# A change to a kernel

A Trainium2 kernel in raw Bass. Each change is traced through the code before it is run; then its result is given, and at the end why.

## The inputs

From the reference program:

~~~python
D_MODEL = 1024
BATCH = 1
SEQ = 512
DEPTH = 2
CHUNK = 64
SB_BLOCK = 128
EPS = 1e-6
GLA_HEADS = 4
GLA_HEAD_K = 64
GLA_HEAD_V = 128
GLA_DK = GLA_HEADS * GLA_HEAD_K
GLA_DV = GLA_HEADS * GLA_HEAD_V
GLA_GATE_RANK = 16
GLA_GATE_NORMALIZER = 16.0
SB_HEADS = 8
SB_HEAD_DIM = 64
SB_D = SB_HEADS * SB_HEAD_DIM
MIX_WIDTH = GLA_DV + SB_D
IN_WIDTH = 2 * GLA_DK + 2 * GLA_DV + GLA_GATE_RANK + 3 * SB_D
CONV_WIDTH = 31
D_FF = -(-8 * D_MODEL // (3 * 256)) * 256
N_EVEN = (DEPTH + 1) // 2
N_ODD = DEPTH // 2
N_MIXERS = 2
HEAD_DIM = 64
V_DIM = 2 * HEAD_DIM
N_HEADS = D_MODEL // V_DIM
QK_WIDTH = N_HEADS * 2 * HEAD_DIM
V_WIDTH = N_HEADS * V_DIM
ROT_DIM = HEAD_DIM // 4
ROPE_THETA = 500000.0
Q_BLOCK = 128
CONV_WIDTH_2 = 3
CONV_DIM = D_MODEL
D_FF_2 = 4 * D_MODEL
N_ATTN = (DEPTH + 1) // 2
N_CONV = DEPTH // 2
_drawn_inputs = setup_inputs
def setup_inputs(seed=0):
    out = dict(first_inputs(seed))
    for name, value in second_inputs(seed + 1).items():
        if name != "x":
            out[name + "_2"] = value
    return out
def setup_inputs(seed=0):
    import zlib
    import numpy as np
    out = dict(_drawn_inputs(seed))
    spreads = {}
    factors = {'hy_sb_q_norm': 4.013,
     'hy_sb_k_norm': 4.421,
     'attn_lambda_q2_2': 7.912,
     'attn_lambda_k2_2': 6.676,
     'attn_subln_g_2': 4.758,
     'norm_mixer_post_2': 3.661,
     'norm_mlp_pre_2': 3.684,
     'norm_mlp_post_2': 3.978,
     'attn_lambda_q1_2': 64.0,
     'attn_lambda_k1_2': 8.0}
    for name, (base, spread) in spreads.items():
        noise = np.random.default_rng([zlib.crc32(name.encode()), seed]).standard_normal(out[name].shape)
        drawn = base * np.exp(spread * noise) if base else spread * noise
        out[name] = __import__('jax').numpy.asarray(drawn.astype(out[name].dtype))
    for name, factor in factors.items():
        out[name] = (out[name] * factor).astype(out[name].dtype)
    return out
~~~

## The kernel

This version passes the check below. Parts that the changes do not touch are left out, as marked.

~~~python
from contextlib import ExitStack
import numpy as np
import concourse.bass as bass
from concourse import mybir
F32 = mybir.dt.float32
F32R = mybir.dt.float32r
ACT = mybir.ActivationFunctionType
ALU = mybir.AluOpType
AX = mybir.AxisListType
P = 128
T = 512
D = 1024
KB = D // P
TB = T // P
EPS = 1e-6
NEG = -1e30
LN_EXP = "natural_log_exp_and_others"
# ... lines 18 to 32 stand in the diff
T_PW1 = T_FF0 + 68
T_PW2 = T_PW1 + 16
T_FF1 = T_PW2 + 8
T_DV = T_FF1 + 68
T_DA = T_DV + 8
# ... lines 38 to 42 left out
NT = T_MLP1 + 64
assert T_SB + 8 == T_WO and NT % RING == 0
_cols = {}
# ... lines 46 to 49 left out
    _cols[_name] = _at
    _at += _n
NVEC = _at
# ... lines 53 to 59 left out
NEXACT = 5 * P
class Tile:
    def __init__(self, n, rounds=0):
        self.n, self.rounds = n, rounds
        self.slot = n % RING
    def plus(self, d):
        return Tile(self.n + d, self.rounds)
    @property
    def count(self):
        return self.rounds * RING + (self.n + 1)
# ... lines 70 to 76 stand in the diff
        def sb(name, shape, dt=F32, where=ctx):
            return where.enter_context(nc.sbuf_tensor(name, shape, dt))
        ps = ctx.enter_context(nc.psum_tensor("ps", [P, 8, 512], F32))
# ... lines 80 to 85 stand in the diff
        vec = sb("vec", [P, NVEC])
        const = sb("const", [P, NCONST])
        exact = sb("exact", [P, NEXACT], F32R)
        sq = sb("sq", [P, 2, T])
        acc = sb("acc", [P, T])
        lnb = sb("lnb", [P, T])
        rrow = sb("rrow", [P, T])
# ... lines 93 to 96 left out
        def cst(name, rows=slice(None), cols=None):
            a, n = _consts[name]
            return const[rows, a:a + (cols or n)]
        def cst_r(name):
            a, n = _consts[name]
            return exact[:, a:a + n]
        def col(name, j=0):
            a = _cols[name] + j
            return vec[:, a:a + 1] if isinstance(a, int) else vec[:, bass.ds(a, 1)]
        def block_of(x, q):
            return x[:, q] if isinstance(q, int) else x[:, bass.ds(q, 1)].rearrange("p a t -> p (a t)")
        def arena(**shapes):
            scope = ExitStack()
            with scope:
                return {k: scope.enter_context(nc.sbuf_tensor(k, [P] + list(v[:-1] if v[-1] is F32R else v),
                                                              F32R if v[-1] is F32R else F32))
                        for k, v in shapes.items()}
        A = {}
        hyb = ExitStack()
        with hyb:
            A["sv"] = sb("sv", [P, TB, T], F32, hyb)
            A.update(arena(glr=(T,), wg2=(256,), la=(TB, 256), gk=(TB, 256), gq=(2, T), wgl=(D, F32R),
                           gv=(TB, T), sr=(4, T), gt=(D,), dec=(2, 8), wgr=(D,), wgh=(D, F32R)))
            A.update(arena(_glr=(T,), _wg2=(256,), _la=(TB, 256), _gk=(TB, 256), _gq=(2, T), _wgl=(D,),
                           _gv=(TB, T), _sr=(4, T), _gt=(D,), _dec=(2, 8), S=(8, 2, P)))
            A.update(arena(sraw=(2, T), ssq=(2, T), srr=(2, T), sqn=(2, T), vp=(TB, P), _pad=(256,),
                           sl=(2, 1280), sp=(2, 1280), spl=(2, 1280, F32R)))
# ... lines 124 to 131 stand in the diff
        A.update(arena(m=(KB, T), mr=(2, T), mh=(2, T), cb=(2, T), cc=(2, T), cx=(2, T), uc=(2, T + 2),
                       cy=(2, T)))
        loaded = [sem(f"weight_loaded{s}") for s in range(RING)]
        whi_ready = sem("whi_ready")
        wlo_ready = sem("wlo_ready")
        tile_done = sem("tile_done")
        evac_done = sem("evac_done")
# ... lines 139 to 141 left out
        yh_ready, y_ready = sem("yh_ready"), sem("y_ready")
        sq_ready, acc_ready = sem("sq_ready"), sem("acc_ready")
        sum_ready = sem("sum_ready")
        colsum_ready = sem("colsum_ready")
        ln_ready, rrow_ready, rcol_ready = sem("ln_ready"), sem("rrow_ready"), sem("rcol_ready")
# ... lines 147 to 151 left out
        S = {}
        def s(name):
            if name not in S:
                S[name] = sem(name)
            return S[name]
        for n in ("exact_ready sb_sph sb_spl wglr_in wglr_hi wglr_lo glr_done glr_evac gate_x gate_abs gate_exp gate_ln la_ready suf_ready "
                  "kd_ready kend_ready dec_ready upd_ready state_ready go_ready gsq_ready gsum_ready "
# ... lines 159 to 165 stand in the diff
            s(n)
        for f in (0, 1):
            for n in ("silu", "hid"):
                s(f"ff{f}_{n}")
            s(f"mlp{f}_hid")
        block = ctx.enter_context(nc.Block())
        SUM = {"hyb": 0, "ff0": 1, "pw": 2, "lnvar": 3, "ff1": 4, "da": 5, "da_post": 6, "mlp0": 7, "mlp0_post": 8,
# ... lines 173 to 176 left out
        ACC, at = {}, 0
# ... lines 178 to 186 left out
        def _(sp):
            for name in CREDITED:
                sp.sem_inc(s(name), CREDIT)
            sp.dma_start(vec[:], vecs).then_inc(small_in[0], 16)
            def x_block(k):
                sp.dma_start(h[:, k], x_t[k * P:(k + 1) * P, :]).then_inc(x_in[k], 16)
            def first_tile(j):
                sp.dma_start(raw[:, j], stream[j]).then_inc(loaded[j], 16)
# ... lines 195 to 201 left out
            sp.dma_start(A["wgr"][:], w_glr).then_inc(s("wglr_in"), 16)
            x_block(4)
            x_block(5)
            first_tile(3)
            x_block(6)
# ... lines 207 to 217 stand in the diff
                else:
                    sp.wait_ge(h_added_pool, LAST_POOL.index(k) + 1)
                sp.dma_start(out_t[k * P:(k + 1) * P, :], h[:, k]).then_inc(stored, 16)
            sp.wait_ge(stored, 16 * KB)
        @block.scalar
        def _(act):
            def split_hi(t):
                if t.n + RING >= NT:
                    return
                a = t.plus(RING)
                act.wait_ge(loaded[a.slot], a.loaded)
                act.wait_ge(tile_done, t.count)
                act.activation(whi[:, a.slot], raw[:, a.slot], ACT.Copy).then_inc(whi_ready, 1)
            def square_block(name, k, src):
                if k < 2 and SUM[name]:
                    act.wait_ge(sum_ready, SUM[name])
# ... lines 234 to 236 left out
                act.activation(sq[:, k % 2], src, ACT.Square).then_inc(sq_ready, 1)
            def pre_block(name, k):
                act.activation(xh[:, k], h[:, k], ACT.Copy, scale=col("pre", 8 * PRE[name] + k)).then_inc(xh_ready, 1)
                square_block(name, k, h[:, k])
            def inv_rms(name, n, preload=True, bank=4, out=None):
                if preload:
                    act.preload_act_table_set(LN_EXP)
                act.wait_ge(sum_ready, SUM[name] + 1)
                if SUM[name]:
                    act.wait_ge(rrow_ready, SUM[name])
                act.activation(lnb[:], ps[:, bank], ACT.Ln, scale=1.0 / n, bias=EPS).then_inc(ln_ready, 1)
                act.wait_ge(ln_ready, SUM[name] + 1)
                act.activation(rrow[:] if out is None else out, lnb[:], ACT.Exp, scale=-0.5).then_inc(rrow_ready, 1)
# ... lines 250 to 303 left out
            act.activation(A["dec"][:], ps[:, 6, 0:16].rearrange("p (j n) -> p j n", j=2), ACT.Exp,
                           scale=1.0 / 16).then_inc(s("dec_ready"), 1)
# ... lines 306 to 319 left out
            def gla_rms(hh):
# ... lines 321 to 325 left out
                act.activation(A["S"][:, 2 * hh:2 * hh + 2].rearrange("p a j v -> p (a j v)"), lnb[:], ACT.Exp,
                               scale=-0.5).then_inc(s("grr_ready"), 1)
# ... lines 328 to 332 left out
            def rms_qk(p, c):
# ... lines 334 to 342 left out
                act.activation(A["srr"][:, c], lnb[:], ACT.Exp, scale=-0.5,
                               bias=float(-np.log(8.0)) if c == 0 else 0.0).then_inc(s("sb_rr"), 1)
# ... lines 345 to 397 left out
            def swiglu(f, t0, following):
                name = f"ff{f}"
                inv_rms(name, D)
                def up(g, i):
                    for u in (0, 1):
                        tg = Tile(t0 + 2 * u, g * 6 + i)
                        act.wait_ge(evac_done, tg.count)
                        act.activation(A["ts"][:, u], A["tg"][:, u], ACT.Silu).then_inc(s(name + "_silu"), 1)
                        split_hi(tg)
                        done = g * 8 + i * 2 + (u + 1)
                        act.wait_ge(s(name + "_hid"), done)
                        act.activation(block_of(yh, i * 2 + u), A["th"][:, u],
                                       ACT.Copy).then_inc(yh_ready, 1)
                        split_hi(tg.plus(1))
                with act.Fori(0, 2) as g:
                    with act.Fori(0, 4) as i:
                        up(g, i)
                    for k in range(KB):
                        split_hi(Tile(t0 + 16 + k, g * 6))
                with act.Fori(0, 3) as i:
                    up(2, i)
                for k in range(KB):
# ... lines 420 to 460 stand in the diff
            act.preload_act_table_set(LN_EXP)
            for j in range(3):
                if j == 2:
                    act.wait_ge(s("lam_s"), 1)
                    act.activation(lamt[:, 1], ps[:, 2, 0:2], ACT.Exp).then_inc(s("lam_e"), 1)
# ... lines 466 to 470 left out
            def head_pair(i, before, fill):
                def exps(e, u):
                    n, p, kv = 4 * e + u, u % 2, (u + 1) * P
                    act.wait_ge(s("da_max"), i * 8 + (n + 1))
                    for c in (0, 1):
                        act.activation(A["ex"][:, p, c, 0:kv], ps[:, 2 + 2 * p + c, 0:kv], ACT.Exp,
                                       bias=A["nm"][:, p, c:c + 1], accum_out=A["sm"][:, p, c:c + 1])\
                           .then_inc(s("da_exp"), 1)
                def copy_T(e, u):
                    n, kv, at = 4 * e + u, (u + 1) * P, P * u * (u + 1) // 2
                    act.wait_ge(s("da_T"), i * 8 + (n + 1))
                    act.activation(A["aT"][:, at:at + kv], ps[:, 6, 0:kv], ACT.Copy).then_inc(s("da_aT"), 1)
# ... lines 483 to 565 left out
        def _(dve):
            def split_lo(t):
                if t.n + RING >= NT:
                    return
                a = t.plus(RING)
                dve.wait_ge(whi_ready, a.count)
                dve.tensor_tensor(wlo[:, a.slot], raw[:, a.slot], whi[:, a.slot].bitcast(F32), ALU.subtract)\
                   .then_inc(wlo_ready, 1)
# ... lines 574 to 577 left out
            def scaled(dst, t, bank):
                dve.wait_ge(tile_done, t.count)
                dve.tensor_tensor(dst, ps[:, bank], rrow[:], ALU.mult).then_inc(evac_done, 1)
# ... lines 581 to 678 left out
                        dve.tensor_copy(A["S"][:, n, j], upd).then_inc(s("state_ready"), 1)
                    else:
                        dve.wait_ge(s("state_ready"), 2 * (n - 1) + j + 1)
                        dve.scalar_tensor_tensor(A["S"][:, n, j], A["S"][:, n - 1, j], A["dec"][:, j, n:n + 1], upd,
                                                 ALU.mult, ALU.add).then_inc(s("state_ready"), 1)
# ... lines 684 to 709 left out
                dve.scalar_tensor_tensor(A["sp"][:, hh], flat[:, b * 512:b * 512 + 1280], 0.0, A["sl"][:, hh],
                                         ALU.max, ALU.add).then_inc(s("sb_sp"), 1)
# ... lines 712 to 758 left out
            def swiglu(f, t0, following):
                name = f"ff{f}"
                dve.wait_ge(rrow_ready, SUM[name] + 1)
                def up(g, i):
                    for u in (0, 1):
# ... lines 764 to 768 left out
                        done = g * 8 + i * 2 + (u + 1)
                        dve.wait_ge(s(name + "_silu"), done)
                        dve.wait_ge(evac_done, tu.count)
                        dve.tensor_tensor(A["th"][:, u], A["ts"][:, u], A["tu"][:, u], ALU.mult)\
                           .then_inc(s(name + "_hid"), 1)
                        dve.wait_ge(yh_ready, g * 8 + i * 2 + (yh0 + u + 1))
                        at = bass.ds(i * 2 + u, 1)
                        dve.wait_ge(s(name + "_hid"), done)
                        dve.tensor_tensor(yl[:, at].rearrange("p a t -> p (a t)"), A["th"][:, u],
                                          yh[:, at].rearrange("p a t -> p (a t)").bitcast(F32), ALU.subtract)\
                           .then_inc(y_ready, 1)
# ... lines 780 to 786 left out
                with dve.Fori(0, 3) as i:
                    up(2, i)
                for k in range(KB):
                    add_to_h(Tile(t0 + 60 + k), k, following)
# ... lines 791 to 866 stand in the diff
            for k in range(KB):
                add_to_h(Tile(T_PW2 + k), k, "ff1", "b_pw2")
            swiglu(1, T_FF1, "da")
            a = _cols["lam"]
            dve.tensor_tensor(lamt[:, 0], vec[:, a:a + 4:2], vec[:, a + 1:a + 4:2], ALU.mult).then_inc(s("lam_p"), 1)
# ... lines 872 to 876 left out
            dve.wait_ge(rrow_ready, SUM["da"] + 1)
            dve.wait_ge(rcol_ready, 2)
            for r in range(2):
# ... lines 880 to 882 left out
                dve.wait_ge(tile_done, T_DV + 4 * r + 4)
                for t in range(TB):
                    dve.tensor_scalar(A["dv"][:, t, 512 * r:512 * r + 512], ps[:, 4 * (1 - r) + t], rcol[:, t:t + 1], None,
                                      ALU.mult).then_inc(evac_done, 1)
# ... lines 887 to 901 left out
            def head_pair(i, before, fill):
# ... lines 903 to 907 left out
                def combine(e, u):
                    n, p, kv = 4 * e + u, u % 2, (u + 1) * P
                    done = i * 8 + (n + 1)
# ... lines 911 to 971 left out
            def mlp(f, t0):
# ... lines 973 to 975 left out
                def up(g, i):
                    for j in range(4):
# ... lines 978 to 984 left out
                        done = g * 8 + i * 4 + (j + 1)
                        dve.wait_ge(s(name + "_hid"), done)
                        dve.wait_ge(yh_ready, g * 8 + i * 4 + (yh0 + j + 1))
                        at = bass.ds(i * 4 + j, 1)
# ... lines 989 to 1010 left out
            with dve.Fori(0, 2) as i:
                for u in range(4):
# ... lines 1013 to 1020 left out
                    at = i * 16 + 4 * u
# ... lines 1022 to 1047 left out
        def _(pool):
            def sum_squares(name):
                for k in range(KB - (name in BY_PE)):
                    pool.wait_ge(sq_ready, (SUM[name] - (SUM[name] > 3)) * KB + k + 1)
                    if k == 0:
                        if SUM[name]:
                            pool.wait_ge(sum_ready, SUM[name])
                            pool.wait_ge(acc_ready, ACC[name])
                        pool.tensor_copy(acc[:], sq[:, 0]).then_inc(acc_ready, 1)
                    else:
                        pool.wait_ge(acc_ready, ACC[name] + k)
                        pool.tensor_tensor(acc[:], acc[:], sq[:, k % 2], ALU.add).then_inc(acc_ready, 1)
            for p in range(SB_PAIRS):
                if p == 0:
                    pool.wait_ge(evac_done, T_SB)
# ... lines 1063 to 1065 left out
                for hh in (0, 1):
                    pool.wait_ge(s("sb_sp"), 2 * p + hh + 1)
                    for r in (0, 512, 896, 1024):
                        last = pool.tensor_tensor(A["sp"][:, hh, r:r + P], A["sp"][:, hh, r:r + P], cst("mask_sb"),
                                                  ALU.mult)
# ... lines 1071 to 1095 stand in the diff
                if not isinstance(pair, int) or pair:
                    pool.wait_ge(s("da_o"), pair * 2 + (e - 1) + CREDIT)
                pool.wait_ge(evac_done, T_DA)
                pool.tensor_copy(A["vh"][:, e], A["dv"][:, :, bass.ds(pair * 256 + e * 128, P)])\
                    .then_inc(s("da_vh"), 1)
            def rotated(pair, e, c):
                done = pair * 4 + (2 * e + c + 1)
                if not isinstance(pair, int) or pair:
                    pool.wait_ge(s("da_s"), pair * 8 + (4 * e - 4))
                pool.wait_ge(evac_done, done + T_DA)
                pool.tensor_tensor(A["dq"][:, e, c], A["draw"][:, c], cst("cos"), ALU.mult).then_inc(s("da_rc"), 1)
                pool.wait_ge(s("da_rc"), done)
                pool.wait_ge(s("da_shs"), done)
                pool.tensor_tensor(A["dq"][:, e, c], A["dq"][:, e, c], A["dsh"][:, c], ALU.add)\
                    .then_inc(s("da_qn"), 1)
# ... lines 1111 to 1124 left out
        def _(pe):
# ... lines 1126 to 1131 left out
            def tile(t, bank, hi, lo, ready=None, base=0, blocks=KB, free=None):
                pe.wait_ge(wlo_ready, t.count)
                if free is None:
                    if t.n >= RING:
                        pe.wait_ge(evac_done, t.count - RING)
                else:
                    pe.wait_ge(evac_done, free)
                w_h = whi[:, t.slot].rearrange("p (k n) -> p k n", k=KB)
                w_l = wlo[:, t.slot].rearrange("p (k n) -> p k n", k=KB)
                for k in range(blocks):
                    if ready is not None:
                        pe.wait_ge(ready, base + (k + 1))
                    mm = passes(ps[:, bank], w_h[:, k], w_l[:, k], hi[:, k], lo[:, k], k == 0, k == blocks - 1)
                mm.then_inc(tile_done, 1)
# ... lines 1146 to 1158 left out
            def wide(t, j, rows, cols, bank=0, free=None):
# ... lines 1160 to 1170 left out
                mm.then_inc(tile_done, 1)
            def row_sum(name, bank=4):
                if name in BY_PE:
                    pe.wait_ge(acc_ready, ACC[name] + KB - 1)
                    pe.matmul(ps[:, bank], cst("ones"), acc[:], start=True, stop=False)
                    pe.wait_ge(sq_ready, (SUM[name] - (SUM[name] > 3) + 1) * KB)
# ... lines 1177 to 1180 left out
                mm.then_inc(sum_ready, 1)
            def col_sum(name, bank=5):
                last_by_pe = name in BY_PE
                pe.wait_ge(acc_ready, ACC[name] + (KB - 1 if last_by_pe else ADDS[name]))
                if last_by_pe:
                    pe.wait_ge(sq_ready, (SUM[name] - (SUM[name] > 3) + 1) * KB)
                for tb in range(TB):
                    tok = slice(tb * P, (tb + 1) * P)
                    mm = pe.matmul(ps[:, bank, tb:tb + 1], acc[:, tok], cst("ones", cols=1), start=True,
                                   stop=not last_by_pe)
# ... lines 1191 to 1199 stand in the diff
                pe.wait_ge(wlo_ready, t0.plus(tiles - 1).count)
                pe.wait_ge(evac_done, t0.count - 1)
                w_h = [whi[:, j].rearrange("p (k n) -> p k n", k=KB) for j in range(tiles)]
                w_l = [wlo[:, j].rearrange("p (k n) -> p k n", k=KB) for j in range(tiles)]
                pe.wait_ge(hi_ready, base + 1)
                for j in range(tiles):
                    pe.matmul(ps[:, j], w_h[j][:, 0], hi[:, 0], start=True, stop=False)
                    pe.matmul(ps[:, j], w_l[j][:, 0], hi[:, 0], start=False, stop=False)
                pe.wait_ge(ready, base + 1)
                for j in range(tiles):
                    pe.matmul(ps[:, j], w_h[j][:, 0], lo[:, 0], start=False, stop=False)
                for k in range(1, KB - 1 - tail):
                    pe.wait_ge(ready, base + (k + 1))
                    for j in range(tiles):
                        passes(ps[:, j], w_h[j][:, k], w_l[j][:, k], hi[:, k], lo[:, k], False, False)
                for j in range(tiles):
                    for k in range(KB - 1 - tail, KB):
                        if j == 0:
                            pe.wait_ge(ready, base + (k + 1))
                        mm = passes(ps[:, j], w_h[j][:, k], w_l[j][:, k], hi[:, k], lo[:, k], False, k == KB - 1)
                    mm.then_inc(tile_done, 1)
                    if name and j == 1:
                        row_sum(name)
# ... lines 1223 to 1413 left out
            def swiglu(f, t0, y0):
# ... lines 1415 to 1425 left out
                with pe.Fori(0, 4) as i:
                    up(Tile(t0 + 24, i))
                down(Tile(t0 + 40), y0 + 8)
                with pe.Fori(0, 3) as i:
# ... lines 1430 to 1470 stand in the diff
            for j in range(4):
                if j == 2:
                    pe.wait_ge(evac_done, T_DV)
                    pe.wait_ge(s("lam_p"), 1)
                    pe.matmul(ps[:, 2, 0:2], cst("ones"), lamt[:, 0], start=True, stop=True).then_inc(s("lam_s"), 1)
# ... lines 1476 to 1480 left out
            pe.wait_ge(rrow_ready, SUM["da"] + 1)
# ... lines 1482 to 1485 left out
            def head_pair(i, before, fill):
                def scores(e, blocks):
                    pe.wait_ge(s("da_qn"), i * 4 + (2 * e + 2) + CREDIT)
                    for u in blocks:
                        n, kv = 4 * e + u, (u + 1) * P
                        if n >= 2:
                            pe.wait_ge(s("da_exp"), i * 16 + 2 * (n - 1) + CREDIT)
# ... lines 1493 to 1513 left out
                def values(e, u):
                    n, at = 4 * e + u, P * u * (u + 1) // 2
# ... lines 1516 to 1594 left out
Y0 = {"ff0": 4, "pw": 26, "ff1": 34, "da": 56, "mlp0": 64, "sc": 96, "mlp1": 104}
# ... lines 1596 to 1602 left out
def _stream(a):
# ... lines 1604 to 1615 left out
    def swiglu(f):
        out, at = [], 0
# ... lines 1618 to 1648 left out
def _vectors(a):
    f = np.zeros((P, NVEC), a["x"].dtype)
    def put(name, v, at=0):
# ... lines 1652 to 1668 left out
    put("sbq", np.tile(a["hy_sb_q_norm"][0], 2))
    put("sbk", np.tile(a["hy_sb_k_norm"][0], 2))
    put("subln", a["attn_subln_g_2"][0])
    f[:, _cols["conv_w"]:_cols["conv_w"] + 24] = a["conv_w_2"][0].reshape(3, KB, P).transpose(2, 1, 0).reshape(P, -1)
# ... lines 1673 to 1678 stand in the diff
    def put(name, v):
        at, n = _consts[name]
        f[:, at:at + n] = v
    put("ident", p == c)
    put("ones", 1.0)
# ... lines 1684 to 1700 left out
def kernel(**inputs):
# ... lines 1702 to 1705 left out
    glr = np.concatenate([w_in[:, 1536:1552], np.zeros((D, P - 16), w_in.dtype)], axis=1)
    arrays = {
        "x_t": np.ascontiguousarray(a["x"][0].T),
        "stream": _stream(a),
        "w_glr": np.ascontiguousarray(_narrow(glr, 0, 0)),
# ... lines 1711 to 1716 stand in the diff
    out_t = nc.dram_tensor("out_t", (D, T), F32, kind="ExternalOutput").ap()
    build(nc, *args, out_t)
    got = run_bass_kernel_spmd(nc, [arrays], core_ids=[0]).results[0]["out_t"]
    return np.ascontiguousarray(np.asarray(got).T)[None]
~~~

## The check

Each version is built for the chip and then run in the instruction-level simulator with its race detector on. The run must end, and the outputs must be finite and agree with the reference within bounds. A version can fail by a data race, a semaphore race, a deadlock, NaN or inf, wrong values, a read of memory that it has not written, or a refusal by the build. The simulator fills memory that was never written with NaN and refuses most reads of bytes that still belong to an earlier tile.

## Change 1, to the kernel above

~~~diff
--- before.py
+++ after.py
@@ -18,15 +18,21 @@
 RING = 4
 FIRST = 3
 TAPS = 31
-TAPS_PE = 6
-TAPS_POOL = 10
+SHIFTS = 4
+TAP_GROUPS = 6
+TAPS_PE = SHIFTS * TAP_GROUPS
+TAPS_OWN = TAPS - TAPS_PE
 PAD = TAPS - 1
+COPY = T + SHIFTS * (TAP_GROUPS - 1)
+TAPW = SHIFTS * TAP_GROUPS * 32
+PIVOT = 2
+CENTERED = 5
 FF_GROUPS = (8, 8, 6)
 MLP_GROUPS = 4
 SB_HEADS, DA_HEADS, GLA_HEADS = 8, 8, 4
 SB_PAIRS = SB_HEADS // 2
 CREDIT = 1
-CREDITED = "da_ln cv_padd da_qn cv_pe da_o da_exp da_aT da_rr da_ot".split()
+CREDITED = "da_ln da_qn da_o da_exp da_aT da_rr da_ot".split()
 LAMBDA_INIT = 0.2
 T_GQ, T_GV, T_GR, T_SV, T_SB, T_WO = 1, 4, 8, 12, 16, 24
 T_FF0 = T_WO + 8
@@ -70,7 +76,7 @@
     @property
     def loaded(self):
         return self.rounds * 16 + 16 * (self.n // RING + 1)
-def build(nc, x_t, stream, w_glr, w_gate, vecs, consts, out_t):
+def build(nc, x_t, stream, w_glr, w_gate, vecs, consts, taps, out_t):
     with ExitStack() as ctx:
         def sem(name):
             return ctx.enter_context(nc.semaphore(name))
@@ -80,6 +86,9 @@
         flat = ps[:].rearrange("p b c -> p (b c)")
         h = sb("h", [P, KB, T])
         xh, xl = sb("xh", [P, KB, T], F32R), sb("xl", [P, KB, T], F32R)
+        early = ExitStack()
+        with early:
+            tapw = sb("tapw", [P, KB, SHIFTS, TAP_GROUPS, 32], F32, early)
         yh, yl = sb("yh", [P, KB, T], F32R), sb("yl", [P, KB, T], F32R)
         raw = sb("raw", [P, RING, D])
         whi, wlo = sb("whi", [P, RING, D], F32R), sb("wlo", [P, RING, D], F32R)
@@ -124,8 +133,7 @@
             A.update(arena(_sraw=(2, T), _ssq=(2, T), _srr=(2, T), _sqn=(2, T), _vp=(TB, P), _pad2=(256,),
                            sph=(2, 1280, F32R)))
         A.update(arena(tg=(2, T), ts=(2, T), tu=(2, T), th=(2, T)))
-        A.update(arena(t1=(2, T), t2=(2, T), t3=(2, T), ub=(2, T + PAD), pr=(4, T), pa=(2, T), odd=(2, T),
-                       dg=(2, TAPS_PE, P), wt=(2, TAPS_PE), cv=(KB, T), mu=(T,)))
+        A.update(arena(t3=(2, T), ub=(2, T + PAD), u4=(3, SHIFTS, COPY), cv=(KB, T), mu=(T,), s1=(T,)))
         A.update(arena(dv=(TB, D), draw=(2, T), dsh=(2, T), dq=(2, 2, T), vh=(2, TB, P), ex=(2, 2, T),
                        da=(2, T), aT=(1280,), dot=(T,), nm=(2, 2), sm=(2, 2), rc=(2, 2),
                        r1=(2, 1)))
@@ -159,7 +167,8 @@
                   "gln_ready grr_ready gt_ready gy_ready silu_r "
                   "sb_sq sb_sum sb_ln sb_rr sb_qn sb_vp sb_z sb_abs sb_exp sb_ln2 sb_sp sb_mask sb_acc sb_w "
                   "sb_o sb_yh sb_yl "
-                  "var_mm cen_sq wt_ready pw_sg pw_u pw_zero dg_ready cv_pe cv_prod cv_padd cv_chain cv_done mu_sum mu_copied cen_ready ln_t ln_s "
+                  "taps_in u4_in0 u4_in1 u4_in2 pw_t1 pw_t2 pw_sg pw_u pw_zero cv_pe cv_chain cv_done piv_sum piv_mm piv_ready cen_ready cen_sq "
+                  "ln_s1 ln_acc mean_mm mean_neg mean_sq ln_var cen_again ln_t ln_s "
                   "lam_p lam_s lam_e lam_ready "
                   "da_sh da_shs da_rc da_qn da_vh da_s da_max da_exp da_rcp da_r1 da_t da_a da_T da_aT da_o da_sq da_sum "
                   "da_ln da_rr da_ot sc_u sc_y sc_zero").split():
@@ -207,11 +216,33 @@
             x_block(7)
             sp.dma_start(const[:], consts).then_inc(small_in[1], 16)
             sp.dma_start(A["wg2"][0:17, :], w_gate).then_inc(small_in[2], 16)
-            with sp.Fori(1, NT // RING) as r:
+            def load(r, j):
+                sp.wait_ge(wlo_ready, r * RING + (j + 1 - RING))
+                sp.dma_start(raw[:, j], stream[bass.ds(r * RING + j, 1)].rearrange("a p c -> (a p) c"))\
+                  .then_inc(loaded[j], 16)
+            def spread(b):
+                arrived = s(f"u4_in{b % 3}")
+                sp.wait_ge(s("pw_u"), b + 1)
+                if b >= 3:
+                    sp.wait_ge(s("cv_pe"), 4 * (b - 2))
+                for d in range(SHIFTS):
+                    for i in range(4):
+                        sp.dma_start(A["u4"][32 * d:32 * d + 32, b % 3, i], A["ub"][32 * i:32 * i + 32, b % 2, d:d + COPY])\
+                          .then_inc(arrived, 16)
+            with sp.Fori(1, (T_PW1 + 8) // RING) as r:
                 for j in range(RING):
-                    sp.wait_ge(wlo_ready, r * RING + (j + 1 - RING))
-                    sp.dma_start(raw[:, j], stream[bass.ds(r * RING + j, 1)].rearrange("a p c -> (a p) c"))\
-                      .then_inc(loaded[j], 16)
+                    load(r, j)
+            sp.wait_ge(tile_done, T_PW1)
+            sp.dma_start(tapw[:], taps.rearrange("p (b i m c) -> p b i m c", b=KB, i=SHIFTS, m=TAP_GROUPS))\
+              .then_inc(s("taps_in"), 16)
+            for b in range(KB):
+                n = T_PW1 + 8 + 2 * b
+                load(n // RING, n % RING)
+                load(n // RING, n % RING + 1)
+                spread(b)
+            with sp.Fori((T_PW1 + 24) // RING, NT // RING) as r:
+                for j in range(RING):
+                    load(r, j)
             for k in range(KB):
                 if k in LAST_DVE:
                     sp.wait_ge(h_added, 8 * 3 + LAST_DVE.index(k) + 1)
@@ -420,41 +451,41 @@
                     down_tile(Tile(t0 + 60 + k), k, following)
             swiglu(0, T_FF0, "pw")
             inv_rms("pw", D)
-            with act.Fori(0, 4) as i:
-                act.preload_act_table_set("sigmoid_and_others")
-                for u in (0, 1):
-                    split_hi(Tile(T_PW1 + 2 * u, i))
-                    t = Tile(T_PW1 + 2 * u + 1, i)
-                    act.wait_ge(evac_done, t.count)
-                    act.activation(A["t3"][:, u], A["t2"][:, u], ACT.Sigmoid,
-                                   bias=vec[:, bass.ds(i * 2 + (_cols["b_pw1"] + 8 + u), 1)]).then_inc(s("pw_sg"), 1)
-                    split_hi(t)
-                    act.wait_ge(s("pw_u"), i * 2 + (u + 1))
-                    adds = TAPS_POOL - 1
-                    for m in range(TAPS_POOL):
-                        k = TAPS_PE + m
-                        free = max(m - 4, 1) if m >= 4 else 0
-                        act.wait_ge(s("cv_padd"), i * (2 * adds) + (u * adds + free) + CREDIT)
-                        act.activation(A["pr"][:, (u * TAPS_POOL + m) % 4], A["ub"][:, u, k:k + T], ACT.Copy,
-                                       scale=vec[:, bass.ds(i * (2 * TAPS) + (_cols["w_dw"] + u * TAPS + k), 1)])\
-                           .then_inc(s("cv_prod"), 1)
-            act.preload_act_table_set(LN_EXP)
-            for k in range(KB):
+            act.preload_act_table_set("sigmoid_and_others")
+            def cen_square(k):
                 act.wait_ge(s("cen_ready"), k + 1)
                 if k >= 2:
-                    act.wait_ge(s("var_mm"), k - 1)
+                    act.wait_ge(s("ln_acc"), max(k - 2, 1))
                 else:
                     act.wait_ge(sum_ready, SUM["lnvar"])
                 act.activation(sq[:, k % 2], A["cv"][:, k], ACT.Square).then_inc(s("cen_sq"), 1)
-            inv_rms("lnvar", D, preload=False)
+            for b in range(KB):
+                split_hi(Tile(T_PW1 + 2 * b))
+                t = Tile(T_PW1 + 2 * b + 1)
+                act.wait_ge(s("pw_t2"), b + 1)
+                if b >= 2:
+                    act.wait_ge(s("pw_u"), b - 1)
+                act.activation(A["t3"][:, b % 2], ps[:, t.slot], ACT.Sigmoid, bias=col("b_pw1", 8 + b))\
+                   .then_inc(s("pw_sg"), 1)
+                split_hi(t)
+                for k in {5: (0, 1), 6: (2, 3), 7: (4,)}.get(b, ()):
+                    cen_square(k)
+            act.preload_act_table_set(LN_EXP)
+            for k in range(CENTERED, KB):
+                cen_square(k)
+            act.wait_ge(s("ln_var"), 1)
+            act.wait_ge(rrow_ready, SUM["lnvar"])
+            act.activation(lnb[:], A["t3"][:, 0], ACT.Ln, bias=EPS).then_inc(ln_ready, 1)
+            act.wait_ge(ln_ready, SUM["lnvar"] + 1)
+            act.activation(rrow[:], lnb[:], ACT.Exp, scale=-0.5).then_inc(rrow_ready, 1)
             for k in range(KB):
                 act.wait_ge(s("ln_t"), k + 1)
                 if k >= 2:
                     act.wait_ge(y_ready, Y0["pw"] + k - 1)
-                act.activation(A["t2"][:, k % 2], A["t1"][:, k % 2], ACT.Silu, bias=col("ln_b", k))\
+                act.activation(A["u4"][:, 1, k % 2, 0:T], A["u4"][:, 0, k % 2, 0:T], ACT.Silu, bias=col("ln_b", k))\
                    .then_inc(s("ln_s"), 1)
                 act.wait_ge(s("ln_s"), k + 1)
-                act.activation(yh[:, k], A["t2"][:, k % 2], ACT.Copy).then_inc(yh_ready, 1)
+                act.activation(yh[:, k], A["u4"][:, 1, k % 2, 0:T], ACT.Copy).then_inc(yh_ready, 1)
             for k in range(KB):
                 down_tile(Tile(T_PW2 + k), k, "ff1")
             swiglu(1, T_FF1, "da")
@@ -791,76 +822,140 @@
             swiglu(0, T_FF0, "pw")
             dve.memset(A["ub"][:, :, 0:PAD], 0.0).then_inc(s("pw_zero"), 1)
             dve.wait_ge(rrow_ready, SUM["pw"] + 1)
-            first_own = TAPS_PE + TAPS_POOL
-            own = TAPS - first_own
-            steps = own + 2
-            def gated(i, u):
-                ta = Tile(T_PW1 + 2 * u, i)
-                scaled(A["t1"][:, u], ta, ta.slot)
-                split_lo(ta)
-                scaled(A["t2"][:, u], ta.plus(1), ta.slot + 1)
-                dve.wait_ge(s("pw_sg"), i * 2 + (u + 1))
-                dve.wait_ge(evac_done, ta.count)
+            def take_value(b):
+                t = Tile(T_PW1 + 2 * b)
+                dve.wait_ge(tile_done, t.count)
+                dve.tensor_tensor(ps[:, t.slot], ps[:, t.slot], rrow[:], ALU.mult).then_inc(s("pw_t1"), 1)
+                split_lo(t)
+            def take_gate(b):
+                t = Tile(T_PW1 + 2 * b + 1)
+                dve.wait_ge(tile_done, t.count)
+                dve.tensor_tensor(ps[:, t.slot], ps[:, t.slot], rrow[:], ALU.mult).then_inc(s("pw_t2"), 1)
+            def gated(b):
+                t = Tile(T_PW1 + 2 * b)
+                dve.wait_ge(s("pw_sg"), b + 1)
+                dve.wait_ge(s("pw_t1"), b + 1)
                 dve.wait_ge(s("pw_zero"), 1)
-                dve.scalar_tensor_tensor(A["ub"][:, u, PAD:], A["t1"][:, u],
-                                         vec[:, bass.ds(i * 2 + (_cols["b_pw1"] + u), 1)], A["t3"][:, u],
+                if b >= 2:
+                    dve.wait_ge(s(f"u4_in{(b - 2) % 3}"), 16 * SHIFTS * 4 * ((b - 2) // 3 + 1))
+                    dve.wait_ge(s("cv_chain"), TAPS_OWN * (b - 1))
+                dve.scalar_tensor_tensor(A["ub"][:, b % 2, PAD:], ps[:, t.slot], col("b_pw1", b), A["t3"][:, b % 2],
                                          ALU.add, ALU.mult).then_inc(s("pw_u"), 1)
-                split_lo(ta.plus(1))
-            def own_taps(i, u):
-                cvb, at = block_of(A["cv"], i * 2 + u), i * (2 * steps) + u * steps
-                dve.wait_ge(s("pw_u"), i * 2 + (u + 1))
-                for n in range(own):
-                    k, chain = first_own + n, A["odd"][:, u] if n % 2 else cvb
-                    tap = vec[:, bass.ds(i * (2 * TAPS) + (_cols["w_dw"] + u * TAPS + k), 1)]
+                dve.wait_ge(s("pw_u"), b + 1)
+                dve.sem_inc(evac_done, 2)
+                split_lo(t.plus(1))
+            def own_taps(b, n0, n1):
+                for n in range(n0, n1):
+                    k, cvb = TAPS_PE + n, A["cv"][:, b]
+                    u, tap = A["ub"][:, b % 2, k:k + T], col("w_dw", b * TAPS + k)
                     if n == 0:
-                        dve.tensor_scalar(chain, A["ub"][:, u, k:k + T], tap,
-                                          vec[:, bass.ds(i * 2 + (_cols["b_dw"] + u), 1)], ALU.mult, ALU.add)\
-                           .then_inc(s("cv_chain"), 1)
-                    elif n == 1:
-                        dve.tensor_scalar(chain, A["ub"][:, u, k:k + T], tap, None, ALU.mult)\
-                           .then_inc(s("cv_chain"), 1)
+                        dve.wait_ge(s("pw_u"), b + 1)
+                        if b < CENTERED:
+                            op = dve.tensor_scalar(cvb, u, tap, None, ALU.mult)
+                        else:
+                            dve.wait_ge(s("piv_ready"), 1)
+                            op = dve.scalar_tensor_tensor(cvb, u, tap, A["mu"][:], ALU.mult, ALU.add)
                     else:
-                        dve.wait_ge(s("cv_chain"), at + (n - 1))
-                        dve.scalar_tensor_tensor(chain, A["ub"][:, u, k:k + T], tap, chain, ALU.mult, ALU.add)\
-                           .then_inc(s("cv_chain"), 1)
-            def join_taps(i, u):
-                cvb, at, done = block_of(A["cv"], i * 2 + u), i * (2 * steps) + u * steps, i * 2 + (u + 1)
-                dve.wait_ge(s("cv_chain"), at + own)
-                dve.wait_ge(s("cv_pe"), done + CREDIT)
-                dve.tensor_tensor(cvb, ps[:, 5 + u], cvb, ALU.add).then_inc(s("cv_chain"), 1)
-                dve.wait_ge(s("cv_padd"), done * (TAPS_POOL - 1) + CREDIT)
-                dve.tensor_tensor(A["odd"][:, u], A["pa"][:, u], A["odd"][:, u], ALU.add).then_inc(s("cv_chain"), 1)
-                dve.wait_ge(s("cv_chain"), at + steps)
-                dve.tensor_tensor(cvb, A["odd"][:, u], cvb, ALU.add).then_inc(s("cv_done"), 1)
-            gated(0, 0)
-            with dve.Fori(0, 3) as i:
-                own_taps(i, 0)
-                gated(i, 1)
-                join_taps(i, 0)
-                own_taps(i, 1)
-                gated(i + 1, 0)
-                join_taps(i, 1)
-            own_taps(3, 0)
-            gated(3, 1)
-            join_taps(3, 0)
-            own_taps(3, 1)
-            join_taps(3, 1)
-            dve.wait_ge(s("mu_sum"), 1)
-            dve.wait_ge(s("cv_done"), KB)
-            dve.tensor_scalar(A["mu"][:], ps[:, 7], 1.0 / D, None, ALU.mult).then_inc(s("mu_copied"), 1)
-            dve.wait_ge(s("mu_copied"), 1)
-            for k in range(KB):
-                dve.tensor_tensor(A["cv"][:, k], A["cv"][:, k], A["mu"][:], ALU.subtract).then_inc(s("cen_ready"), 1)
-            dve.wait_ge(rrow_ready, SUM["lnvar"] + 1)
+                        dve.wait_ge(s("cv_chain"), TAPS_OWN * b + n)
+                        op = dve.scalar_tensor_tensor(cvb, u, tap, cvb, ALU.mult, ALU.add)
+                    op.then_inc(s("cv_chain"), 1)
+            def join(b):
+                dve.wait_ge(s("cv_chain"), TAPS_OWN * (b + 1))
+                dve.wait_ge(s("cv_pe"), 4 * (b + 1))
+                dve.scalar_tensor_tensor(A["cv"][:, b], ps[:, 5 + b % 2], col("b_dw", b), A["cv"][:, b], ALU.add, ALU.add)\
+                   .then_inc(s("cv_done" if b < CENTERED else "cen_ready"), 1)
+            def pivot_sum():
+                dve.wait_ge(s("cv_done"), PIVOT)
+                dve.tensor_tensor(A["s1"][:], A["cv"][:, 0], A["cv"][:, 1], ALU.add).then_inc(s("piv_sum"), 1)
+            def pivot():
+                dve.wait_ge(s("piv_mm"), 1)
+                dve.tensor_scalar(A["mu"][:], ps[:, 7], -1.0 / (PIVOT * P), None, ALU.mult).then_inc(s("piv_ready"), 1)
+            def center(k):
+                dve.wait_ge(s("piv_ready"), 1)
+                dve.wait_ge(s("cv_done"), k + 1)
+                dve.tensor_tensor(A["cv"][:, k], A["cv"][:, k], A["mu"][:], ALU.add).then_inc(s("cen_ready"), 1)
+            def sum_values(k):
+                dve.wait_ge(s("cen_ready"), k + 1)
+                if k == 1:
+                    dve.wait_ge(s("piv_mm"), 1)
+                    dve.tensor_tensor(A["s1"][:], A["cv"][:, 0], A["cv"][:, 1], ALU.add).then_inc(s("ln_s1"), 1)
+                else:
+                    dve.wait_ge(s("ln_s1"), k - 1)
+                    dve.tensor_tensor(A["s1"][:], A["s1"][:], A["cv"][:, k], ALU.add).then_inc(s("ln_s1"), 1)
+            def sum_cen_squares(k):
+                dve.wait_ge(s("cen_sq"), k + 1)
+                if k == 1:
+                    dve.wait_ge(sum_ready, SUM["lnvar"])
+                    dve.tensor_tensor(acc[:], sq[:, 0], sq[:, 1], ALU.add).then_inc(s("ln_acc"), 1)
+                else:
+                    dve.wait_ge(s("ln_acc"), k - 1)
+                    dve.tensor_tensor(acc[:], acc[:], sq[:, k % 2], ALU.add).then_inc(s("ln_acc"), 1)
+            for b in range(KB):
+                take_value(b)
+                if b >= 3:
+                    join(b - 3)
+                if b == 4:
+                    pivot_sum()
+                if b == 5:
+                    pivot()
+                if b:
+                    own_taps(b - 1, 0, 3)
+                take_gate(b)
+                if b:
+                    own_taps(b - 1, 3, 4)
+                gated(b)
+                if b:
+                    own_taps(b - 1, 4, TAPS_OWN)
+                if b == 5:
+                    center(0)
+                    center(1)
+                    sum_values(1)
+                if b == 6:
+                    center(2)
+                    sum_cen_squares(1)
+                    center(3)
+                    sum_values(2)
+                    sum_values(3)
+                if b == 7:
+                    center(4)
+                    sum_cen_squares(2)
+                    sum_values(4)
+                    sum_cen_squares(3)
+            own_taps(7, 0, TAPS_OWN)
+            join(5)
+            sum_cen_squares(4)
+            sum_values(5)
+            sum_cen_squares(5)
+            join(6)
+            sum_values(6)
+            sum_cen_squares(6)
+            join(7)
+            dve.wait_ge(s("mean_mm"), 1)
+            dve.tensor_scalar(A["mu"][:], ps[:, 7], -1.0 / D, None, ALU.mult).then_inc(s("mean_neg"), 1)
+            dve.wait_ge(s("mean_neg"), 1)
+            dve.tensor_tensor(A["t3"][:, 1], A["mu"][:], A["mu"][:], ALU.mult).then_inc(s("mean_sq"), 1)
+            dve.wait_ge(s("mean_sq"), 1)
+            dve.wait_ge(sum_ready, SUM["lnvar"] + 1)
+            dve.scalar_tensor_tensor(A["t3"][:, 0], ps[:, 4], 1.0 / D, A["t3"][:, 1], ALU.mult, ALU.subtract)\
+               .then_inc(s("ln_var"), 1)
+            def center_again(k):
+                dve.tensor_tensor(A["cv"][:, k], A["cv"][:, k], A["mu"][:], ALU.add).then_inc(s("cen_again"), 1)
             def ln_lo(k):
                 dve.wait_ge(yh_ready, Y0["pw"] + k + 1)
-                dve.tensor_tensor(yl[:, k], A["t2"][:, k % 2], yh[:, k].bitcast(F32), ALU.subtract).then_inc(y_ready, 1)
+                dve.tensor_tensor(yl[:, k], A["u4"][:, 1, k % 2, 0:T], yh[:, k].bitcast(F32), ALU.subtract)\
+                   .then_inc(y_ready, 1)
+            center_again(0)
+            center_again(1)
+            dve.wait_ge(rrow_ready, SUM["lnvar"] + 1)
+            dve.wait_ge(s("cv_pe"), 4 * KB)
             for k in range(KB):
-                dve.wait_ge(s("cen_ready"), k + 1)
+                dve.wait_ge(s("cen_again"), k + 1)
                 if k >= 2:
                     dve.wait_ge(s("ln_s"), k - 1)
-                dve.scalar_tensor_tensor(A["t1"][:, k % 2], A["cv"][:, k], col("ln_g", k), rrow[:], ALU.mult,
+                dve.scalar_tensor_tensor(A["u4"][:, 0, k % 2, 0:T], A["cv"][:, k], col("ln_g", k), rrow[:], ALU.mult,
                                          ALU.mult).then_inc(s("ln_t"), 1)
+                if k + 2 < KB:
+                    center_again(k + 2)
                 if k:
                     ln_lo(k - 1)
             ln_lo(KB - 1)
@@ -1071,25 +1166,6 @@
                     last.then_inc(s("sb_mask"), 1)
             sum_squares("ff0")
             sum_squares("pw")
-            adds, prods = TAPS_POOL - 1, TAPS_POOL
-            def taps(i, u):
-                pool.wait_ge(s("cv_pe"), i * 2 + CREDIT)
-                pool.tensor_copy(A["wt"][:, u], vec[:, bass.ds(i * (2 * TAPS) + (_cols["w_dw"] + u * TAPS), TAPS_PE)])\
-                    .then_inc(s("wt_ready"), 1)
-                pool.wait_ge(s("wt_ready"), i * 2 + (u + 1))
-                shape = [P, TAPS_PE, P]
-                pool.tensor_tensor(A["dg"][:, u], cst("ident").unsqueeze(1).to_broadcast(shape),
-                                   A["wt"][:, u].unsqueeze(2).to_broadcast(shape), ALU.mult)\
-                    .then_inc(s("dg_ready"), 1)
-                for m in range(1, TAPS_POOL):
-                    pool.wait_ge(s("cv_prod"), i * (2 * prods) + (u * prods + m + 1))
-                    pool.wait_ge(s("cv_padd"), i * (2 * adds) + (u * adds + m - 1) + CREDIT)
-                    product = A["pr"][:, (u * prods + m) % 4]
-                    pool.tensor_tensor(A["pa"][:, u], A["pr"][:, u * prods % 4] if m == 1 else A["pa"][:, u],
-                                       product, ALU.add).then_inc(s("cv_padd"), 1)
-            with pool.Fori(0, 4) as i:
-                taps(i, 0)
-                taps(i, 1)
             sum_squares("ff1")
             sum_squares("da")
             def stage(pair, e):
@@ -1191,9 +1267,9 @@
                     if last_by_pe:
                         mm = pe.matmul(ps[:, bank, tb:tb + 1], sq[:, 1, tok], cst("ones", cols=1), start=False, stop=True)
                 mm.then_inc(colsum_ready, 1)
-            def keep_clock(n):
+            def keep_clock(n, bank=7):
                 for _ in range(n):
-                    pe.matmul(ps[:, 7], cst_r("ident"), exact[:, 0:T], start=True, stop=True)
+                    pe.matmul(ps[:, bank], cst_r("ident"), exact[:, 0:T], start=True, stop=True)
             def first_round(t0, tiles, hi, lo, hi_ready, ready, base, name=None, tail=0):
                 if name:
                     keep_clock(15)
@@ -1430,41 +1506,43 @@
                     up(Tile(t0 + 48, i))
                 down(Tile(t0 + 60), y0 + 16, FF_GROUPS[2])
             swiglu(0, T_FF0, Y0["ff0"])
-            def conv(i, u):
-                pe.wait_ge(s("dg_ready"), i * 2 + (u + 1))
-                pe.wait_ge(s("pw_u"), i * 2 + (u + 1))
-                if u or not isinstance(i, int):
-                    pe.wait_ge(s("cv_done"), i * 2 + (u - 1))
-                for k in range(TAPS_PE):
-                    mm = pe.matmul(ps[:, 5 + u], A["dg"][:, u, k], A["ub"][:, u, k:k + T], start=k == 0,
-                                   stop=k == TAPS_PE - 1)
-                mm.then_inc(s("cv_pe"), 1)
+            def conv(b):
+                pe.wait_ge(s("taps_in"), 16)
+                pe.wait_ge(s(f"u4_in{b % 3}"), 16 * SHIFTS * 4 * (b // 3 + 1))
+                if b >= 2 + CENTERED:
+                    pe.wait_ge(s("cen_ready"), b - 1)
+                elif b >= 2:
+                    pe.wait_ge(s("cv_done"), b - 1)
+                for m in range(TAP_GROUPS):
+                    for i in range(4):
+                        mm = pe.matmul(ps[32 * i:32 * i + 32, 5 + b % 2], tapw[:, b, i, m],
+                                       A["u4"][:, b % 3, i, SHIFTS * m:SHIFTS * m + T], start=m == 0,
+                                       stop=m == TAP_GROUPS - 1)
+                        if m == TAP_GROUPS - 1:
+                            mm.then_inc(s("cv_pe"), 1)
             tile(Tile(T_PW1), 0, xh, xl, x_ready, 8 * PRE["pw"])
             row_sum("pw")
-            tile(Tile(T_PW1 + 1), 1, xh, xl)
-            tile(Tile(T_PW1 + 2), 2, xh, xl)
-            conv(0, 0)
-            tile(Tile(T_PW1 + 3), 3, xh, xl)
-            with pe.Fori(1, 4) as i:
-                tile(Tile(T_PW1, i), 0, xh, xl)
-                conv(i - 1, 1)
-                tile(Tile(T_PW1 + 1, i), 1, xh, xl)
-                tile(Tile(T_PW1 + 2, i), 2, xh, xl)
-                conv(i, 0)
-                tile(Tile(T_PW1 + 3, i), 3, xh, xl)
-            conv(3, 1)
-            for k in range(KB):
-                pe.wait_ge(s("cv_done"), k + 1)
-                mm = pe.matmul(ps[:, 7], cst("ones"), A["cv"][:, k], start=k == 0, stop=k == KB - 1)
-            mm.then_inc(s("mu_sum"), 1)
-            for k in range(KB):
-                pe.wait_ge(s("cen_sq"), k + 1)
-                mm = pe.matmul(ps[:, 4], cst("ones"), sq[:, k % 2], start=k == 0, stop=k == KB - 1)
-                if k < KB - 1:
-                    mm.then_inc(s("var_mm"), 1)
-            mm.then_inc(sum_ready, 1)
-            first_round(Tile(T_PW2), FIRST, yh, yl, yh_ready, y_ready, Y0["pw"])
-            for j in range(FIRST, KB):
+            for n in range(1, 2 * KB):
+                tile(Tile(T_PW1 + n), n % RING, xh, xl)
+                if n == 9:
+                    pe.wait_ge(s("piv_sum"), 1)
+                    pe.matmul(ps[:, 7], cst("ones"), A["s1"][:], start=True, stop=True).then_inc(s("piv_mm"), 1)
+                if n >= 5 and n % 2:
+                    conv((n - 5) // 2)
+            conv(6)
+            conv(7)
+            pe.wait_ge(s("ln_s1"), KB - 2)
+            pe.wait_ge(s("piv_ready"), 1)
+            pe.matmul(ps[:, 7], cst("ones"), A["s1"][:], start=True, stop=False)
+            pe.wait_ge(s("ln_acc"), KB - 2)
+            pe.matmul(ps[:, 4], cst("ones"), acc[:], start=True, stop=False)
+            pe.wait_ge(s("cen_ready"), KB)
+            pe.matmul(ps[:, 7], cst("ones"), A["cv"][:, KB - 1], start=False, stop=True).then_inc(s("mean_mm"), 1)
+            pe.wait_ge(s("cen_sq"), KB)
+            pe.matmul(ps[:, 4], cst("ones"), sq[:, (KB - 1) % 2], start=False, stop=True).then_inc(sum_ready, 1)
+            keep_clock(15, 5)
+            first_round(Tile(T_PW2), RING, yh, yl, yh_ready, y_ready, Y0["pw"], None, 1)
+            for j in range(RING, KB):
                 tile(Tile(T_PW2 + j), j % RING, yh, yl)
             swiglu(1, T_FF1, Y0["ff1"])
             pe.wait_ge(rrow_ready, SUM["ff1"] + 1)
@@ -1673,6 +1751,12 @@
     for n, v in enumerate(("q1", "k1", "q2", "k2")):
         f[:64, _cols["lam"] + n] = a[f"attn_lambda_{v}_2"][0]
     return f
+def _taps(a):
+    w = a["cv_w_dw"][0][:TAPS_PE].reshape(TAP_GROUPS, SHIFTS, KB, SHIFTS, 32)
+    f = np.zeros((SHIFTS, 32, KB, SHIFTS, TAP_GROUPS, 32), w.dtype)
+    for c in range(32):
+        f[:, c, :, :, :, c] = w[:, :, :, :, c].transpose(1, 2, 3, 0)
+    return f.reshape(P, KB * TAPW)
 def _constants():
     f = np.zeros((P, NCONST), np.float32)
     p, c = np.arange(P)[:, None], np.arange(P)[None, :]
@@ -1711,6 +1795,7 @@
         "w_gate": np.ascontiguousarray(np.concatenate([a["hy_w_gate2"][0], a["hy_b_gate"]], axis=0)),
         "vecs": _vectors(a),
         "consts": _constants(),
+        "taps": _taps(a),
     }
     nc = bacc.Bacc("TRN2", target_bir_lowering=False, num_devices=1)
     args = [nc.dram_tensor(n, v.shape, mybir.dt.from_np(v.dtype), kind="ExternalInput").ap() for n, v in arrays.items()]
~~~

### Trace

1. The hunks in order.
- Constants: SHIFTS=4, TAP_GROUPS=6, TAPS_PE=24, TAPS_OWN=7, COPY=532, TAPW=768. CREDITED loses cv_padd and cv_pe.
- `build` gains `taps`; `tapw` is laid out under `yh`/`yl`.
- The arena drops t1, t2, pr, pa, odd, dg, wt and adds u4, s1.
- Semaphore names change.
- SP: loads are split around eight `spread(b)`.
- ACT: sigmoid reads PSUM; new `cen_square`; variance comes from t3.
- DVE: new gating, seven own taps, joins, pivot, sums, second centering.
- Pool: its tap code is removed.
- PE: `keep_clock` takes a bank; `conv` uses 32-column matmuls in banks 5/6; sums use banks 7 and 4; first round is RING tiles with tail 1.
- Host: `_taps`, and `taps` last in `arrays`.

2. Space. tapw is 8·4·6·32·4 = 24576 bytes, and yh plus yl 32768, so the early scope adds nothing. The new arena is 4096+4336+25536+16384+2048+2048 = 54448 bytes; the old one was 57632. It shrinks.

3. Does the tapw load hit live yh/yl? SP runs `sp.wait_ge(tile_done, T_PW1)`. T_PW1=100, so every ff0 down tile has finished, and its inputs were waited on through yh_ready/y_ready. The next write of yh follows ln_t, and DVE has `dve.wait_ge(s("cv_pe"), 4 * KB)` before its first ln_t. All 32 marks mean the last tapw read is over.

4. Overlays with the ff arena: t3 lies on tg, ub on ts and the start of tu, u4 on tu/th and beyond. The pad memset comes after DVE has waited on the last ff0_hid, which follows its ts reads. ACT writes t3 after pw_t2. The u4 DMA follows pw_u and tile_done 100. For ff1, ub's DMA readers are covered by u4_in, then conv, then cv_pe 32.

5. Loads. The first loop runs rounds 1 to 26, tiles 4–107. Block b loads 108+2b and 109+2b, ending at 123; the last loop starts at round 31, tile 124. No gap. For b=0 the waits are wlo_ready 105 and 106, met by `split_lo` in take_value(0) and gated(0), whose tiles 104 and 105 are already in. For b=7 they are 119 and 120, from take_value(7) and gated(7).

6. The spread shapes. Source `ub[32i:32i+32, b%2, d:d+COPY]` reaches 3+532=535 of 542 columns, all zeroed or written; gated waits pw_zero. Each spread makes 16 DMAs, 256 increments, and each wait is for the full 256·(b//3+1). Can increments of spread 3 help a wait for spread 0? Spread 3 waits cv_pe 4, and conv(0) has itself waited for 256. No partial count is used.

7. Is ub overwritten early? gated(b) waits u4_in of b−2 and cv_chain 7·(b−1). For b=2 that is 256 and 7; own_taps(0) was finished in trip 1. For b=7 it is u4_in2 at 512 and 42. Closed.

8. Tap mathematics. u4 partition 32d+c, slot i, holds ub[32i+c, d+t]. Group m reads at 4m, at most 20+512=532. Tap is 4m+d. `_taps` reshapes to (m,d,b,i,c) and stores (d,c,b,i,m,c), zero elsewhere. Flattened, this matches `(b i m c)`. Own taps are 24–30 at `b*TAPS+k`. All 31 taps appear once.

9. Legality of conv. The stationary operand is [128,32], moving 128×512, output at partitions 0, 32, 64, 96. The Trainium skill's TensorE page permits those output starts as column tiles. Its PSUM page makes `first_mm` clear bank by written quadrant, so four groups open in one bank do not clear each other. All matmuls use row group 0–127, so no row tiles share a bank. What the builder itself asks of start 96 is not printed.

10. Banks 5/6. conv(2) waits cv_done 1, conv(6) cv_done 5. conv(7) waits cen_ready 6: centers 0–4 give five and join(5) the sixth, so bank 6 was read. `keep_clock(15, 5)` follows cen_ready 8, hence join(6).

11. Tile banks. DVE now scales in PSUM in place and credits `dve.sem_inc(evac_done, 2)`. Does this release a bank too soon? It follows waits on pw_sg and pw_u, so ACT's read of the gate bank and DVE's read of the value bank are complete. Tile 104 waits 101; evac goes 100→102 at gated(0). Tile 115 waits 112, reached at gated(5). Final count is 116, what first_round asks (`t0.count - 1`). A VectorE op here has at most one PSUM input.

12. Deadlock walk. DVE trip 3 joins block 0: conv(0) stands after tile n=5, before n=6, which take_value(3) has already needed. Trip 4 does pivot_sum; PE waits for piv_sum after n=9, while take_value(4) needs only n=8. Trip 5 pivots and centers 0, 1; ACT's squares 0, 1 follow split_hi of tile 111. Trip 6's take_value needs whi of tile 116, issued by ACT after those squares, whose inputs trip 5 supplied. Trip 7 likewise: squares 2, 3 need centers and ln_acc 1 from trip 6. At the end conv(6) and conv(7) precede PE's waits on ln_s1 6 and ln_acc 6, so joins 6 and 7 proceed. No cycle.

13. Squares. sq is double buffered; square k waits ln_acc max(k−2,1). k=4 needs 2, meaning sq of 2 was added; k=7 needs 5. The acc write waits sum_ready 3, after pw's row sum. PE adds square 7 after cen_sq 8. Pool's ff1 sum waits sum_ready 4, so the removed Pool waits are not missed.

14. Means. s1 is rewritten after piv_mm; bank 7 after piv_ready. mu starts as minus the pivot mean, added to blocks 0–4 by center and to 5–7 through the first own tap, 24. Then mu becomes minus the residual mean, t3[0] = E[c²]−mean², and center_again subtracts it. ACT's reads of cv are complete: ln_var follows sum_ready 4, which needs cen_sq 8. Same-engine reads after writes have their waits: mean_neg, mean_sq, cen_again, ln_s1, cv_chain.

15. LN temporaries in u4: block 0 waits ln_s k−1; block 1 waits y_ready Y0+k−1, which is ln_lo(k−2). rrow is rewritten after ln_var, later than all of DVE's pw scaling, which pw_t1/pw_t2 waits close. first_round with tail 1 covers k=1..5, then 6, 7 per tile; whi slots 0–3 match tile 116's slot 0.

16. Weighing: no fault appears. The riskiest new access is the tapw overlay on yh/yl, closed by the tile_done wait before it and `cv_pe` 4·KB after it. Residual doubt is the builder's view of the 32-column matmuls and of semaphores shared by 16 DMAs. A pass is forecast.

Verdict before the run: it passes the check (chance of passing: 83 in 100).

### Result

The version passed the check. It also gave the right result on a Trainium2 chip.

## Why change 1 passed

A near version failed with a data race:

~~~text
PsumBankConflict: PSUM bank conflict (core 0): DVE READ(ps) and the earlier PE WRITE(ps) both use PSUM bank 7, partitions 0-31, and nothing orders them: the earlier instruction is PE instruction #3375 and engine DVE is only synchronized with PE instructions through #3359.
Prior Instruction I-9714 :  PE Matmult out=[dt.float32@ps_set+3584:[[4096, 128], [1, 512]]] in=[dt.float32r@exact_set:[[640, 128], [1, 512]], dt.float32r@exact_set:[[640, 128], [1, 128]]] start_tensor_calc=True stop_tensor_calc=True tile_size=(128, 128) tile_position=(0, 0) 
[cut]
~~~

From that version to this one:

~~~diff
--- before.py
+++ after.py
@@ -1268,7 +1268,7 @@
                         mm = pe.matmul(ps[:, bank, tb:tb + 1], sq[:, 1, tok], cst("ones", cols=1), start=False, stop=True)
                 mm.then_inc(colsum_ready, 1)
-            def keep_clock(n):
+            def keep_clock(n, bank=7):
                 for _ in range(n):
-                    pe.matmul(ps[:, 7], cst_r("ident"), exact[:, 0:T], start=True, stop=True)
+                    pe.matmul(ps[:, bank], cst_r("ident"), exact[:, 0:T], start=True, stop=True)
             def first_round(t0, tiles, hi, lo, hi_ready, ready, base, name=None, tail=0):
                 if name:
@@ -1541,5 +1541,5 @@
             pe.wait_ge(s("cen_sq"), KB)
             pe.matmul(ps[:, 4], cst("ones"), sq[:, (KB - 1) % 2], start=False, stop=True).then_inc(sum_ready, 1)
-            keep_clock(15)
+            keep_clock(15, 5)
             first_round(Tile(T_PW2), RING, yh, yl, yh_ready, y_ready, Y0["pw"], None, 1)
             for j in range(RING, KB):
~~~

The place most easily broken is the run of clock-keeping matmuls issued before `first_round(Tile(T_PW2), ...)`. PE has just closed the mean in bank 7 with `.then_inc(s("mean_mm"), 1)`, and DVE waits only on `mean_mm` before it reads `ps[:, 7]` into `mu`. PE does not wait for that read before those matmuls.

The near version called `keep_clock(15)`, which writes `ps[:, 7]`. The message names DVE's read and a PE write of bank 7 (`ps_set+3584` is 7·512, with `exact` as the source), with DVE synchronized only through #3359. #3375 is 16 later: if waits take no number, that is the square matmul and fifteen `keep_clock` matmuls after the mean matmul, so the pair is very likely `mean_neg`'s read and the last of them.

`keep_clock(15, 5)` writes bank 5 instead. Its last DVE reader is `join(6)` (5 + 6 % 2 = 5). PE has already passed `pe.wait_ge(s("cen_ready"), KB)`: five centers plus joins 5, 6 and 7 make 8.

The rule is the message's and the Trainium skill's PSUM page's: two engines may not use one bank and quadrant unordered. The version also gave the right result on a chip; no chip run of the near version is shown.

The trace in hindsight. The forecast was right. Step 10 decided it: "`keep_clock(15, 5)` follows cen_ready 8, hence join(6)", and the recount gives 5 + 3 = 8.

Step 14 orders bank 7's earlier reuse by `piv_ready`; no step notes that no PE wait stands between DVE's later `mean_neg` read and the clock-keeping matmuls, which is why the bank argument matters. Step 16 named the `tapw` overlay as riskiest; the near run shows a narrower place.

The passes settle step 9's doubt about output start 96 and step 16's about 32-column matmuls and the shared semaphores. Step 13 rests partly on left-out `row_sum` lines.

To carry over. When a change adds filler matmuls or moves a sum to another PSUM bank, find the last reader of the filler's bank on another engine and the wait on PE that follows that read; a semaphore from PE to the reader orders only the write before it.
